# A change to a kernel

A Trainium2 kernel in raw Bass. Each change is traced through the code before it is run; then its result is given, and at the end why.

## The inputs

From the reference program:

~~~python
D_MODEL = 2048
BATCH = 1
SEQ = 256
DEPTH = 1
DEC_BATCH = 8
DEC_SEQ = 8
PAST_LEN = 2048
PAGE_SIZE = 128
N_META = 16
MIX_WIDTH = D_MODEL
GLA_WIDTH = MIX_WIDTH // 2
GLA_HEADS = 4
GLA_DV = GLA_WIDTH // GLA_HEADS
GLA_DK = GLA_DV // 2
GLA_KEY_WIDTH = GLA_HEADS * GLA_DK
GLA_RANK = 16
GLA_GATE_NORM = 16.0
GLA_CHUNK = 64
S5_WIDTH = MIX_WIDTH - GLA_WIDTH
S5_GROUP = 16
S5_GROUPS = S5_WIDTH // S5_GROUP
S5_STATE = 64
N_GROUPS = 4
EXPERTS_PER_GROUP = 8
N_EXPERTS = N_GROUPS * EXPERTS_PER_GROUP
EXPERT_HIDDEN = D_MODEL // 4
TOP_K = 2
EXPERT_BLOCK = 128
EPS = 1e-6
IN_COLS = 2 * GLA_KEY_WIDTH + 2 * GLA_WIDTH + GLA_RANK + S5_WIDTH
kernel_name = 'hymba_gla_s5_hmoe_step'
~~~

The reference program's inputs, by name, type and shape:

~~~text
x_prompt: float32 [1, 256, 2048]
x_sample: float32 [8, 8, 2048]
state_gla: float32 [1, 8, 4, 128, 256]
state_s5_re: float32 [1, 8, 64, 64]
state_s5_im: float32 [1, 8, 64, 64]
meta: float32 [16, 2048]
g_mix: float32 [1, 2048]
w_in: float32 [1, 2048, 4112]
w_gk2: float32 [1, 16, 512]
b_gk: float32 [1, 512]
g_gla: float32 [1, 4, 256]
lam_re: float32 [1, 64, 64]
lam_im: float32 [1, 64, 64]
log_dt: float32 [1, 64]
s5_b_re: float32 [1, 64, 64, 16]
s5_b_im: float32 [1, 64, 64, 16]
s5_c_re: float32 [1, 64, 16, 64]
s5_c_im: float32 [1, 64, 16, 64]
d_skip: float32 [1, 64, 16]
w_glu: float32 [1, 1024, 1024]
b_glu: float32 [1, 1024]
w_out: float32 [1, 2048, 2048]
g_ffn: float32 [1, 2048]
w_rg: float32 [1, 2048, 4]
b_rg: float32 [1, 4]
w_re: float32 [1, 4, 2048, 8]
b_re: float32 [1, 4, 8]
w_gate: float32 [1, 32, 2048, 512]
w_up: float32 [1, 32, 2048, 512]
w_down: float32 [1, 32, 512, 2048]
g_final: float32 [2048]
~~~

## The kernel

This version passes the check below. Parts that the changes do not touch are left out, as marked.

~~~python
import math
from contextlib import ExitStack
import concourse.bass as bass
from concourse import mybir
F32 = mybir.dt.float32
I32 = mybir.dt.int32
U32 = mybir.dt.uint32
BF16 = mybir.dt.bfloat16
ALU = mybir.AluOpType
ACT = mybir.ActivationFunctionType
AX = mybir.AxisListType
D = 2048
KT = D // 128
N_META, SEQ, NSEQ, DSEQ = 16, 256, 8, 8
NPRE = N_META + SEQ
NS = NSEQ * DSEQ
T = NPRE + NS
TO = SEQ + NS
# ... lines 19 to 26 left out
NCS = NS // CL
NCH = NCP + NCS
SPC = CL // DSEQ
NG, EPG, NE, HID = 4, 8, 32, 512
CAP = 32
EPR = 4
SLOTS = EPR * CAP
# ... lines 34 to 40 stand in the diff
MAGIC = 1.5 * 2.0 ** 23
TWO_PI_1 = 6.28125
TWO_PI_2 = 0.0019350051879882812
TWO_PI_3 = 2.0 * math.pi - TWO_PI_1 - TWO_PI_2
BIG = 3.0e38
NO_ROW = 4096
# ... lines 47 to 67 left out
    def sync(self):
        if self.n:
            self.eng.wait_ge(self.sem, self.n)
class Region:
    def __init__(self, arena, start, size):
        self.arena, self.at, self.end = arena, start, start + size
    def take(self, *shape, parts=128):
        n = int(math.prod(shape))
        a = self.arena[0:parts, self.at:self.at + n]
        self.at += n
        assert self.at <= self.end, (self.at, self.end)
        if len(shape) == 1:
            return a
        names = "abcd"[:len(shape)]
        return a.rearrange(f"p ({' '.join(names)}) -> p {' '.join(names)}", **dict(zip(names[1:], shape[1:])))
def bc(ap, axis, n):
    shape = list(ap.shape)
    assert shape[axis] == 1
    shape[axis] = n
    return ap.broadcast_to(shape)
def build(nc, A):
    ctx = ExitStack()
    with ctx:
        def sem(name):
            return ctx.enter_context(nc.semaphore(name))
        arena = ctx.enter_context(nc.sbuf_tensor("arena", [128, ARENA], F32))
        ps = ctx.enter_context(nc.psum_tensor("ps", [128, 8, 512], F32))
        SIZE_A, SIZE_B, SIZE_C, SIZE_D = 24576, 8192, 5120, 12288
        at_b = SIZE_A
        at_c = at_b + SIZE_B
        at_d = at_c + SIZE_C
        at_x = at_d + SIZE_D
        ra = Region(arena, 0, SIZE_A)
        E = ra.take(2, 2, 4 * T)
        E = [E[:, b].rearrange("p r (j t) -> p r j t", j=4) for b in range(2)]
        at_xn = ra.at
        xnT = ra.take(KT, T)
        at_u = ra.at
# ... lines 106 to 108 left out
        at_v = ra.at
        vT = ra.take(2, NCH, H * CL)
        rT = ra.take(8, TO)
        aT = ra.take(T, parts=RANK)
        at_g = ra.at
        bG = ra.take(NCH, H, CL)
        wgk = ra.take(H * DK, parts=RANK)
        wa = ra.take(KT, RANK)
        gmask32 = ra.take(384)
        glu_t = [Region(arena, ra.at - 384, 384).take(TO), Region(arena, at_g - T, T).take(TO)]
        xr = arena[0:XT_ROWS, at_v:at_v + 3 * D].rearrange("p (t d) -> p t d", t=3)
        r = Region(arena, at_g, NCH * H * CL)
        h0 = r.take(2, NSEQ, NJ)
        ah0 = r.take(2, NJ, NSEQ)
        r = Region(arena, 0, at_xn)
        sstate = [r.take(SPC, H, DV), Region(arena, at_xn, 4096).take(SPC, H, DV)]
# ... lines 125 to 129 left out
        o_all = Region(arena, at_u, 2688).take(NCH - 1, DV)
        r = Region(arena, 0, SIZE_A)
        wpiece = [r.take(2048) for _ in range(12)]
        ring = [arena[:, at_b + 4096 * i:at_b + 4096 * (i + 1)] for i in range(2)]
        r = Region(arena, at_b, SIZE_B)
        Psel = r.take(3, SLOTS)
        slot = r.take(SLOTS)
        destf = r.take(3, 2)
        tokf, toki = r.take(3), r.take(3).bitcast(I32)
# ... lines 139 to 144 stand in the diff
        ssq, slotq = r.take(4), r.take(1)
        fold2, x4h = r.take(2, CAP), r.take(EPR)
        r = Region(arena, at_b + D, SIZE_B - D)
        xT = r.take(KT, SLOTS)
        GUs = r.take(HID)
        Hs = r.take(4, CAP)
        HT = r.take(4, CAP)
        xrow = r.take(D)
        rt = Region(arena, at_b + SIZE_B - 1024, 1024)
        mixT = Region(arena, at_c, SIZE_C).take(16, TO)
        hnT = Region(arena, at_c, SIZE_C).take(KT, TO)
        r = Region(arena, at_c, SIZE_C)
        Os = r.take(D)
        slotB, ewtB = r.take(2, TO), r.take(2, TO)
        Wh, Wsel = r.take(2, TO), r.take(TO)
        diag = Region(arena, at_c, D).take(3, 4, 128)
        r = Region(arena, at_c, 8 * TO)
# ... lines 162 to 165 left out
        r = Region(arena, at_c + 8 * TO, 8 * TO)
        Bt = r.take(2, NJ, 16)
        At = r.take(2, NJ, 17)
        r = Region(arena, at_c + 8 * TO, 512)
# ... lines 170 to 172 left out
        r = Region(arena, at_d, SIZE_D)
        eb = r.take(NCH, H, CL)
        en = r.take(NCH, H, CL)
        at_z = r.at
        zT = r.take(8, TO)
        at_S = r.at
        S = r.take(H, DV)
        BT = r.take(2, 8, 128)
        CT = r.take(2, 8, 128)
        at_m = r.at
# ... lines 183 to 187 left out
        pad = Region(arena, at_z, 2560).take(2, 8, 128)
        c_ld = Region(arena, at_S, 1024).take(2, 8, P)
        r = Region(arena, at_d, 2816)
        P1, P2 = r.take(2, T), r.take(2, T)
        Gs = [r.take(2, T), r.take(2, T)]
        ets = Region(arena, at_d, 1344).take(4, 17, 16)
        hrow = Region(arena, at_d, 6144).take(3, D)
        hn = Region(arena, at_d + 6144, 6144).take(3, D)
        r = Region(arena, at_x, ARENA - at_x)
        ident = r.take(128)
# ... lines 198 to 200 left out
        gmix = r.take(KT)
        warm = r.take(1, parts=1)
        at_vec = r.at
        ggla, dsk, bgk, bglu = r.take(8), r.take(8), r.take(H), r.take(8)
        vecs = arena[:, at_vec:at_vec + 28]
        at_x2 = r.at
        Q1 = [r.take(2, T), r.take(2, T)]
        Q2 = r.take(2, T)
        dec = [r.take(T), r.take(T)]
        r = Region(arena, at_x2, 2688)
        Kexp = r.take(H * SPC, 128)
        Vn = [r.take(DV) for _ in range(2)]
        gffn = Region(arena, at_x2, 2688).take(D)
# ... lines 214 to 222 stand in the diff
        ewt = r.take(3, 2)
        slotp = r.take(1)
        slotpi = r.take(1).bitcast(I32)
        ovexp = r.take(EPR * NOP).bitcast(I32)
        novf = r.take(1).bitcast(I32)
        ssum = r.take(16)
        tri, ones = r.take(128), r.take(128)
        iota32 = r.take(NE)
# ... lines 231 to 239 stand in the diff
        tri16, ones16 = r.take(64).bitcast(BF16), r.take(64).bitcast(BF16)
        x4, x1 = r.take(3, NG), r.take(3, 1)
        u2 = [r.take(3, 2) for _ in range(6)]
        u1 = [r.take(3, 1) for _ in range(6)]
        cnt, ov, ovc, t32 = r.take(NE), r.take(NE), r.take(NE), [r.take(NE), r.take(NE)]
        novb = r.take(NE)
        logT = Region(arena, at_b + D, 2 * TO).take(2, TO, parts=NL)
        ovcmp = r.take(EPR * NOP, NE)
        ovf = r.take(EPR * NOP)
        hjunk = Region(arena, at_d + 6144 + 1024, 256).take(256)
        xss = Region(arena, at_g + 1024, 16).take(2, 3)
# ... lines 251 to 316 left out
        ffn_loaded = sem("ffn_loaded")
        wr_ready = sem("wr_ready")
# ... lines 319 to 323 left out
        logits_done = sem("logits_done")
# ... lines 325 to 333 left out
        p_step, p_half = sem("p_step"), sem("p_half")
        p_ready = sem("p_ready")
        x_turned = sem("x_turned")
        hn_stored = sem("hn_stored")
        xrow_cleared = sem("xrow_cleared")
        rows_named, row_known, rows_loaded = sem("rows_named"), sem("row_known"), sem("rows_loaded")
# ... lines 340 to 358 left out
        gfinX_loaded = sem("gfinX_loaded")
# ... lines 360 to 376 left out
        TR = [128, 128, 64]
        BU = [(2, 3), (5, 6)]
        (LR, LI, LDT, DT, X, TH, N_, R_, T1, T2, CARG, MAG, SI, CO, ABR, ABI, DEN, RDEN, FR, FI) = range(20)
# ... lines 380 to 385 left out
        hn_rows = nc.dram_tensor("hn_rows", (TO, D), F32, kind="Internal").ap()
# ... lines 387 to 392 left out
        def _(sp):
# ... lines 394 to 413 left out
            sp.dma_start(ldt_ld, A["log_dt"][0].rearrange("(j g) -> j g", g=2)).then_inc(ldt_loaded, 16)
            for r_, name in enumerate(("lam_re", "lam_im")):
                sp.dma_start(lam_ld[:, r_, :], A[name][0].rearrange("(j g) p -> j (g p)", g=2)).then_inc(lam_loaded, 16)
            sp.dma_start(xr[0:N_META, 0, :], A["meta"]).then_inc(x_loaded[0], 16)
# ... lines 418 to 433 left out
            sp.dma_start(wgk, A["w_gk2"][0]).then_inc(small_loaded, 16)
# ... lines 435 to 447 left out
            def expert_weights(e, first, pieces):
                for j in pieces[::2]:
# ... lines 450 to 455 left out
                    if first is not None:
                        sp.wait_ge(weights_used, 12 * first + (used - 12))
# ... lines 458 to 461 left out
            sp.dma_start(A["new_gla_prompt"][0, 0].rearrange("h k v -> k h v"), S).then_inc(s_stored, 16)
# ... lines 463 to 485 left out
            for t in range(3):
                sp.wait_ge(fin_ready, t + 1)
                sp.dma_start(outs[t], hn[0:TR[t], t, :]).then_inc(y_stored, 16)
            sp.wait_ge(y_scattered, 32)
        @block.gpsimd
        def _(pool):
# ... lines 492 to 500 left out
            keep(ident, [[1, 128]], 0, -1).then_inc(ident_made, 1)
# ... lines 502 to 633 left out
            e2 = [(pr(T1), pr(T2)), (pr(X), pr(TH))]
            st.sync()
            st(gp.tensor_copy(Bt[:, 0, :, 1:2], e[0].unsqueeze(2)))
            st(gp.tensor_copy(Bt[:, 1, :, 1:2], e[1].unsqueeze(2)))
            for lvl, (tab, w) in enumerate([(Bt, 2), (Bt, 4), (Bt, 8), (At, 1), (At, 2), (At, 4), (At, 8), (At, 16)]):
                n = e2[lvl % 2]
                cmul(tuple(x.unsqueeze(2) for x in n), tuple(x.unsqueeze(2) for x in e), e, 1)
# ... lines 641 to 662 left out
            for r_, name in enumerate(("re", "im")):
                pool.dma_start(A[f"new_s5_{name}_prompt"].rearrange("l b (j g) p -> (l b j) (g p)", g=2),
                               hlT[0:NJ, 3 * r_, :]).then_inc(stores, 16)
                dst = A[f"new_s5_{name}_sample"].rearrange("l b (j g) p -> (l b j) (g p)", g=2)
# ... lines 667 to 671 left out
            pool.dma_start(hrow[:, 0, :], A["x_prompt"][0, 0:128, :]).then_inc(res_loaded, 16)
            pool.dma_start(hrow[:, 1, :], A["x_prompt"][0, 128:256, :]).then_inc(res_loaded, 16)
            pool.dma_start(hrow[0:NS, 2, :], A["x_sample"].rearrange("b t d -> (b t) d")).then_inc(res_loaded, 16)
            pool.wait_ge(stores, 6 * 16)
            pool.dma_start(gffn, A["g_ffn"].broadcast_to([128, D])).then_inc(ffn_loaded, 16)
# ... lines 677 to 695 stand in the diff
            st(gp.iota(toki, pattern=[[-128, 3]], base=NO_ROW, channel_multiplier=-1))
            st.sync()
            st(gp.affine_select(out=tri, in_=tri, compare_op=ALU.is_ge, fill=0.0, base=-1, pattern=[[1, 128]],
                                channel_multiplier=-1))
# ... lines 700 to 705 stand in the diff
            st.sync()
            pool.sem_inc(rconst, 1)
            for x in range(2):
                st(gp.tensor_tensor(fold2[:, x], ident[:, 2 * CAP * x:2 * CAP * x + CAP],
                                    ident[:, 2 * CAP * x + CAP:2 * CAP * x + 2 * CAP], ALU.add))
            st(gp.tensor_copy(slotL.rearrange("p (x s) -> p x s", x=4), bc(sloti[:, SLOTS - CAP:SLOTS].unsqueeze(1), 1, 4)))
            st(gp.tensor_scalar(slotq, slotp, float(SLOTS * (NROUND - 1)), None, ALU.add))
            st(gp.tensor_tensor(x4h, hmask, iota32[:, 0:EPR], ALU.mult))
            st.sync()
            st(gp.tensor_scalar(slotL, slotL, float(SLOTS * (NROUND - 1)), None, ALU.add))
            st(gp.tensor_tensor(fold.rearrange("p (x s) -> p x s", x=4), bc(fold2[:, 0:1], 1, 4), bc(fold2[:, 1:2], 1, 4),
# ... lines 717 to 721 left out
            pool.sem_inc(rconst, 1)
            for t in range(3):
                pool.wait_ge(hn_ready, t + 1)
                pool.dma_start(hn_rows[128 * t:128 * t + TR[t], :], hn[0:TR[t], t, :]).then_inc(hn_stored, 16)
            pool.dma_start(gfin, A["g_final"].rearrange("(a d) -> a d", a=1).broadcast_to([128, D])).then_inc(gfin_loaded, 16)
# ... lines 727 to 738 stand in the diff
                                        bounds_check=TO - 1, oob_is_err=False).then_inc(rows_loaded, 16)
            pool.wait_ge(rows_ready, 2)
            pool.wait_ge(y_stored, 48)
            pool.wait_ge(yq_final, 1)
            pool.indirect_dma_start(out=A["y_prompt"].rearrange("b t (x d) -> (b t x) d", x=4),
                                    out_offset=bass.IndirectOffsetOnAxis(ap=row_p, axis=0), in_=yq, in_offset=None,
                                    bounds_check=4 * SEQ - 1, oob_is_err=False).then_inc(y_scattered, 16)
            pool.indirect_dma_start(out=A["y_sample"].rearrange("b t (x d) -> (b t x) d", x=4),
                                    out_offset=bass.IndirectOffsetOnAxis(ap=row_s, axis=0), in_=yq, in_offset=None,
                                    bounds_check=4 * NS - 1, oob_is_err=False).then_inc(y_scattered, 16)
        @block.scalar
        def _(act):
            sc = nc.scalar
            st = Steps(act, act_steps)
            act.dma_start(gmix, A["g_mix"][0].rearrange("(p k) -> p k", k=KT)).then_inc(gmix_loaded, 16)
            act.dma_start(vec_ld[0:8], A["g_gla"][0].rearrange("h (m p) -> (h m) p", p=128)).then_inc(vec_loaded, 16)
            act.dma_start(vec_ld[8:16], A["d_skip"][0].rearrange("(c g) x -> c (g x)", g=8)).then_inc(vec_loaded, 16)
            act.dma_start(vec_ld[16:20], A["b_gk"][0].rearrange("(h p) -> h p", p=128)).then_inc(vec_loaded, 16)
            act.dma_start(vec_ld[20:28], A["b_glu"][0].rearrange("(c p) -> c p", p=128)).then_inc(vec_loaded, 16)
            act.wait_ge(ident_made, 1)
            def load_table(func):
                st.sync()
                st(sc.activation(warm, ident[0:1, 0:1], func))
            load_table(ACT.Sqrt)
            def square(t):
                act.wait_ge(x_loaded[t], (32, 16, 32)[t])
                ejunk = arena[0:XT_ROWS, D * t:D * t + D]
# ... lines 766 to 787 left out
            sc.activation(pr(MAG), pr(X), ACT.Exp).then_inc(trig_ready, 1)
# ... lines 789 to 806 left out
            def evacuate(p):
# ... lines 808 to 832 left out
                elif kind == "r":
                    sc.activation(rT[:, i, :], src[:, 0:TO], ACT.Silu).then_inc(proj_read, 1)
                else:
                    if i >= 2:
                        act.wait_ge(mix_s5, i - 1)
                    sc.activation(glu_t[i % 2], src[:, 0:TO], ACT.Sigmoid, bias=bglu[:, i:i + 1]).then_inc(proj_read, 1)
# ... lines 839 to 902 left out
            for i in range(8):
                for t in range(3):
# ... lines 905 to 907 left out
                    sc.activation(hjunk[0:TR[t]], hrow[0:TR[t], t, 256 * i:256 * i + 256], ACT.Square,
                                  accum_out=ssp[0:TR[t], t, i:i + 1]).then_inc(h_ss, 1)
            act.wait_ge(h_rstd, 1)
            sc.activation(ssum[:, 0:3], ssum[:, 0:3], ACT.Sqrt).then_inc(h_rstd, 1)
            for n in range(12):
                t, g_ = n // 4, n % 4
                act.wait_ge(hn_turned, n + 1)
                sc.activation(hnT[:, 4 * g_:4 * g_ + 4, 128 * t:128 * t + TR[t]],
                              ps[:, XB[n % 4], 0:4 * TR[t]].rearrange("p (k t) -> p k t", k=4), ACT.Copy).then_inc(hnT_ready, 1)
            load_table(ACT.Exp)
            act.wait_ge(logits_done, 1)
            sc.activation(logT[:, 1], ps[64:64 + NL, 7, 0:TO], ACT.Copy).then_inc(logitsT_ready, 1)
# ... lines 920 to 923 left out
            def expert(m, i, inputs, last=False):
# ... lines 925 to 936 left out
                for x in range(2):
                    sc.activation(Os[CAP * i:CAP * i + CAP, 512 * x:512 * x + 512],
                                  ps[CAP * x:CAP * x + CAP, 6 + i % 2, :], ACT.Copy).then_inc(out_a, 1)
# ... lines 940 to 963 left out
            def token_root(t):
# ... lines 965 to 968 left out
                sc.activation(ssum[0:TR[t], 8 + t:9 + t], ssum[0:TR[t], 8 + t:9 + t], ACT.Sqrt).then_inc(fin_rstd[t], 1)
# ... lines 970 to 988 left out
        def _(dve):
            ve = nc.vector
            st = Steps(dve, dve_steps)
            def root_inverse(t):
                v = xss[0:XT_ROWS, 0, t:t + 1]
                dve.wait_ge(xn_sq, t + 1)
                ve.tensor_scalar(v, v, 1.0 / D, EPS, ALU.mult, ALU.add).then_inc(xn_mean, 1)
# ... lines 996 to 1001 left out
            ve.tensor_copy(ldt_x, bc(ldt_ld.unsqueeze(2), 2, P)).then_inc(ldt_spread, 1)
# ... lines 1003 to 1008 left out
            for n in range(12):
                t, g = n // 4, n % 4
                dve.wait_ge(xn_turned, n + 1)
                ve.tensor_tensor(xnT[:, 4 * g:4 * g + 4, XT_ROWS * t:XT_ROWS * t + XT_ROWS],
                                 ps[:, XB[n % 4], 0:4 * XT_ROWS].rearrange("p (k t) -> p k t", k=4),
                                 bc(gmix[:, 4 * g:4 * g + 4].unsqueeze(2), 2, XT_ROWS), ALU.mult).then_inc(xn_ready, 1)
# ... lines 1015 to 1036 left out
            def forward(j):
# ... lines 1038 to 1051 left out
                first = P1[:, :, NPRE:T:DSEQ]
# ... lines 1053 to 1060 left out
            def rotate_back(j):
                c, q = j // 4, j % 4
                cs, sn = (bc(E[c % 2][:, r_:r_ + 1, q, :], 1, 2) for r_ in range(2))
                g_, q1 = Gs[j % 2], Q1[j % 2]
# ... lines 1065 to 1075 left out
            def read_y(c):
                dve.wait_ge(h_used, 4 * (c + 1))
                dve.wait_ge(vec_ready, 1)
                ve.scalar_tensor_tensor(out=zT[:, c, :], in0=uT[:, c, N_META:T], scalar=dsk[:, c:c + 1],
                                        in1=ps[:, YB[c % 2], 0:TO], op0=ALU.mult, op1=ALU.add).then_inc(y_read, 1)
# ... lines 1081 to 1119 left out
            ve.tensor_tensor(bp, bc(lastp, 2, CL), bp, ALU.subtract).then_inc(gate_b, 1)
            ve.tensor_tensor(bs, bc(lasts, 2, DSEQ), bs, ALU.subtract).then_inc(gate_b, 1)
# ... lines 1122 to 1181 left out
            st(ve.tensor_tensor(rT, rT, bc(ggla.unsqueeze(2), 2, TO), ALU.mult))
# ... lines 1183 to 1193 left out
            for i in range(8):
                for t in range(3):
# ... lines 1196 to 1199 left out
                    else:
                        d_ = hrow[0:NS, t, 256 * i:256 * i + 128]
                        st(ve.tensor_tensor(d_, d_, ps[0:NS, OB[i % 2][t], 0:128], ALU.add))
                        d_ = hrow[0:NS, t, 256 * i + 128:256 * i + 256]
                        ve.tensor_tensor(d_, d_, ps[NS:2 * NS, OB[i % 2][t], 0:128], ALU.add).then_inc(h_added, 1)
            dve.wait_ge(rconst, 1)
            st(ve.tensor_copy(tri16, tri))
            st(ve.tensor_copy(ones16, ones))
            dve.wait_ge(h_ss, 24)
            for t in range(3):
                st(ve.tensor_reduce(ssum[0:TR[t], t:t + 1], ssp[0:TR[t], t, :], AX.X, ALU.add))
            st.sync()
            ve.tensor_scalar(ssum[:, 0:3], ssum[:, 0:3], 1.0 / D, EPS, ALU.mult, ALU.add).then_inc(h_rstd, 1)
            dve.wait_ge(h_rstd, 2)
# ... lines 1214 to 1220 stand in the diff
                                        in1=gffn[rr], op0=ALU.mult, op1=ALU.mult).then_inc(hn_ready, 1)
            dve.wait_ge(logitsT_ready, 1)
            ve.tensor_tensor(logT[:, 0], logT[:, 1], ps[0:NL, 7, 0:TO], ALU.add).then_inc(logitsT_ready, 1)
            dve.wait_ge(logits_turned, 1)
            for t in range(3):
# ... lines 1226 to 1267 stand in the diff
            st(ve.tensor_reduce(u1[0], x4, AX.X, ALU.add))
            st(ve.tensor_scalar(u1[1], x1, 1.0, None, ALU.add))
            st.sync()
            st(ve.tensor_tensor(u1[2], u1[0], u1[1], ALU.mult))
            st.sync()
            st(ve.reciprocal(ewt[:, :, 0:1], u1[2]))
# ... lines 1274 to 1300 stand in the diff
            st(ve.tensor_scalar(u2[1], u2[1], float(NE - 1), float(CAP), ALU.add, ALU.mult))
            st.sync()
            st(ve.tensor_tensor(u2[1], u2[1], u2[2], ALU.mult))
            st.sync()
            st(ve.tensor_tensor(u2[3], u2[3], u2[1], ALU.add))
            st.sync()
            ve.tensor_copy(destf, u2[3]).then_inc(dest_ready, 1)
            st.sync()
            st(ve.tensor_tensor(ovcmp[0:1], bc(ovc[0:1, :].unsqueeze(1), 1, EPR * NOP),
                                bc(iota32[0:1, 0:EPR * NOP].unsqueeze(2), 2, NE), ALU.is_le))
            st(ve.tensor_scalar(novb[0:1], ovc[0:1, NE - 1:NE].broadcast_to([1, NE]), 1.0 / EPR, None, ALU.mult))
            st.sync()
            st(ve.tensor_reduce(ovf[0:1], ovcmp[0:1], AX.X, ALU.add))
            st(ve.tensor_tensor(novb[0:1], novb[0:1], iota32[0:1], ALU.is_gt))
            st.sync()
            st(ve.tensor_scalar(ovf[0:1], ovf[0:1], float(NE - 1), None, ALU.min))
            st(ve.tensor_reduce(ov[0:1, 0:1], novb[0:1], AX.X, ALU.add))
            st.sync()
            st(ve.tensor_copy(ovexp[0:1], ovf[0:1]))
            st(ve.tensor_copy(novf[0:1], ov[0:1, 0:1]))
            st.sync()
            dve.sem_inc(small_done, 1)
            def to_diagonals():
                for t in range(3):
                    for k in range(4):
                        src = (destf, ewt)[k // 2][0:TR[t], t, k % 2:k % 2 + 1]
                        ve.tensor_scalar(diag[0:TR[t], t, k, 0:TR[t]], ident[0:TR[t], 0:TR[t]], src, None, ALU.mult)\
                            .then_inc(diag_ready, 1)
            def spread_copies():
                for i, dst in enumerate((slotB, ewtB)):
                    dve.wait_ge(spread_done, i + 1)
                    ve.tensor_copy(dst, ps[:, 4 + 2 * i:6 + 2 * i, 0:TO]).then_inc(spread_copied, 1)
            def way_back(m, column=slotp):
                if isinstance(m, int) and m == 0:
                    dve.wait_ge(spread_copied, 2)
                elif column is not slotp:
                    dve.wait_ge(wsel_ready, m)
                    dve.wait_ge(sc_done, 6 * m)
                else:
                    dve.wait_ge(whalf, m)
                    ve.tensor_scalar(slotp, slotp, float(SLOTS), None, ALU.add).then_inc(wstep, 1)
# ... lines 1342 to 1344 left out
                ve.scalar_tensor_tensor(out=Wh, in0=slotB, scalar=column, in1=ewtB, op0=ALU.is_equal, op1=ALU.mult)\
# ... lines 1346 to 1348 left out
            def add_part(m, i, last=False):
# ... lines 1350 to 1352 left out
                d_ = hrow[0:TR[t], t, 1024 * j:1024 * j + 1024]
                ve.tensor_tensor(d_, d_, ps[0:TR[t], b_:b_ + 2, :].rearrange("p b c -> p (b c)"), ALU.add)\
                    .then_inc(last_added if last else sc_added, 1)
            def expert(m, i, inputs, ahead=None, sel=None, column=slotp):
                n, first = EPR * m + i, isinstance(m, int) and m == 0
                back = i == 0 and not first
                if i == 0 and inputs is not None:
                    x_parts(inputs)
                    if sel is not None:
                        select(sel)
                    if first:
                        to_diagonals()
                if back:
                    for x in range(5):
                        add_part(m - 1, x)
# ... lines 1368 to 1374 stand in the diff
                dve.wait_ge(silu_ready, n + 1)
                ve.tensor_tensor(HT, Hs, gate_up(i)[:, :, 1, :], ALU.mult)\
                    .then_inc(hid_ready, 1)
                if back:
                    add_part(m - 1, 5)
                if first and not i:
# ... lines 1381 to 1383 left out
                elif sel is not None:
                    select(sel)
                dve.wait_ge(weights_used, 12 * (n + 1))
                if not first:
                    dve.wait_ge(sc_done, 6 * m)
                for x in range(2, 4):
                    ve.tensor_copy(Os[CAP * i:CAP * i + CAP, 512 * x:512 * x + 512],
                                   ps[CAP * x:CAP * x + CAP, 6 + i % 2, :]).then_inc(out_b, 1)
            def x_parts(m):
                for i in (1, 3):
# ... lines 1394 to 1403 stand in the diff
                for t in range(3):
# ... lines 1405 to 1411 stand in the diff
            expert(0, 3, 1, None, 2)
            with dve.Fori(1, NROUND - 2) as m:
                expert(m, 0, None, m + 1)
                expert(m, 1, None)
                expert(m, 2, None)
                expert(m, 3, m + 1, None, m + 2)
            expert(NROUND - 2, 0, None, NROUND - 1)
            for i in range(1, EPR):
                expert(NROUND - 2, i, None, None, NROUND if i == EPR - 1 else None)
            dve.wait_ge(whalf, NROUND - 1)
            ve.tensor_scalar(slotp, slotp, float(SLOTS), None, ALU.add).then_inc(wskip, 1)
            dve.wait_ge(wskip, 1)
            n_over = dve.value_load(novf[0:1, 0:1], min_val=0, max_val=NOP)
            with dve.Fori(0, NOP) as o:
                with dve.If(n_over > o):
                    expert(o + (NROUND - 1), 0, o + (NROUND - 1), None, o + (NROUND + 1))
                    for i in range(1, EPR):
                        expert(o + (NROUND - 1), i, None)
                dve.nop()
            dve.wait_ge(gfin_loaded, 16)
            def last_norm(t):
                rr = slice(0, TR[t])
                x_ = ssum[rr, 8 + t:9 + t]
                dve.wait_ge(fin_rstd[t], 1)
                ve.tensor_scalar(x_, x_, 1.0 / D, EPS, ALU.mult, ALU.add).then_inc(fin_ss[t], 1)
# ... lines 1437 to 1441 left out
            m_last = n_over + (NROUND - 1)
# ... lines 1443 to 1445 left out
            ve.tensor_reduce(wrow, Wsel, AX.X, ALU.add).then_inc(wrow_ready, 1)
            expert(m_last, 1, None)
            dve.wait_ge(p_ready, 3 * (m_last + 2))
            for t in range(3):
                ve.tensor_scalar(Psel[:, t], slotL, destf[:, t, 0:1], None, ALU.is_equal).then_inc(p_half, 1)
            dve.wait_ge(p_half, 3 * (m_last + 3))
            for t in range(3):
                ve.scalar_tensor_tensor(out=Psel[:, t], in0=slotL, scalar=destf[:, t, 1:2], in1=Psel[:, t],
                                        op0=ALU.is_equal, op1=ALU.add).then_inc(p_ready, 1)
# ... lines 1455 to 1457 left out
            add_part(m_last, 1, True)
            add_part(m_last, 2, True)
            last_norm(0)
            add_part(m_last, 3, True)
# ... lines 1462 to 1468 stand in the diff
            ve.tensor_tensor(rowf, rowf, xcol, ALU.add).then_inc(rowf_ready, 1)
            dve.wait_ge(rowf_ready, 2)
            ve.tensor_copy(row_p, rowf).then_inc(rows_ready, 1)
            ve.tensor_scalar(rowc, rowf, 4.0 * SEQ, 4.0 * NO_ROW, ALU.is_lt, ALU.mult).then_inc(rowf_ready, 1)
# ... lines 1473 to 1488 left out
            ve.tensor_scalar(ssq[:, 1:2], ps[:, 1, 2:3], 1.0 / D, EPS, ALU.mult, ALU.add).then_inc(yq_root, 1)
# ... lines 1490 to 1497 left out
        def _(pe):
            te = nc.tensor
            pe.wait_ge(ident_made, 1)
            pe.wait_ge(lam_loaded, 32)
            for r_ in range(2):
                te.transpose(ps[:, 4, NJ * r_:NJ * r_ + NJ], lam_ld[:, r_, :], ident[0:NJ, 0:NJ])
            pe.wait_ge(ldt_spread, 1)
            te.transpose(ps[:, 4, 2 * NJ:3 * NJ], ldt_x.rearrange("j g p -> j (g p)"), ident[0:NJ, 0:NJ])
            pe.wait_ge(vec_loaded, 64)
            te.transpose(ps[:, 4, 3 * NJ:3 * NJ + 28], vec_ld, ident[0:28, 0:28]).then_inc(prm_turned, 1)
# ... lines 1508 to 1658 left out
            for c in range(NCH - 1):
                pe.wait_ge(o_scaled, c + 1)
                for hf in range(2):
# ... lines 1662 to 1664 left out
                    te.transpose(ps[:, XB[n % 4], 0:128], o_all[:, c, 128 * hf:128 * hf + 128], ident).then_inc(o_turned, 1)
            pe.wait_ge(mix_s5, 8)
            pe.wait_ge(mix_gla, 2 * (NCH - 1))
            for i in range(8):
# ... lines 1669 to 1671 left out
                for t in range(3):
                    if i >= 2:
                        pe.wait_ge(h_added, 3 * (i - 2) + t + 1)
                    for m in range(16):
                        if t < 2:
                            mm = te.matmul(ps[:, OB[i % 2][t], 0:256], mixT[:, m, 128 * t:128 * t + 128], w[:, m, :],
                                           start=(m == 0), stop=(m == 15))
                        else:
                            for x in range(2):
                                mm = te.matmul(ps[NS * x:NS * x + NS, OB[i % 2][t], 0:128], mixT[:, m, SEQ:TO],
# ... lines 1682 to 1684 left out
            for n in range(12):
                t, g_ = n // 4, n % 4
# ... lines 1687 to 1689 left out
                for k in range(4):
                    mm = te.transpose(ps[:, XB[n % 4], TR[t] * k:TR[t] * k + TR[t]], hn[0:TR[t], t, 4 * g_ + k:D:KT],
                                      ident[0:TR[t], 0:TR[t]])
                mm.then_inc(hn_turned, 1)
            pe.wait_ge(hnT_ready, 12)
            for k in range(KT):
                mm = te.matmul(ps[64 * (k % 2):64 * (k % 2) + NL, 7, 0:TO], Wr[:, k, :], hnT[:, k, :],
                               start=(k < 2), stop=(k >= KT - 2))
            mm.then_inc(logits_done, 1)
            pe.wait_ge(logitsT_ready, 2)
            for t in range(3):
                mm = te.transpose(ps[0:TR[t], 4, NL * t:NL * t + NL], logT[:, 0, 128 * t:128 * t + TR[t]], ident[0:NL, 0:NL])
            mm.then_inc(logits_turned, 1)
# ... lines 1703 to 1709 stand in the diff
                pe.wait_ge(p_ready, 3 * (sel + 1))
                for i in quarters:
                    if i == 2:
                        pe.wait_ge(xT_a, 2 * m + 1)
                    if i == 3:
                        pe.wait_ge(xT_b, 2 * m + 1)
                    for k in range(4):
                        for t in range(3):
# ... lines 1718 to 1737 stand in the diff
                for k in range(4):
                    for t in range(3):
                        mm = te.matmul(ps[:, 4 + k, 128 * t:128 * t + TR[t]], ones[0:TR[t], :],
                                       diag[0:TR[t], t, k, 0:TR[t]], start=True, stop=True)
                    if k % 2:
                        mm.then_inc(spread_done, 1)
            def add_back(m, i, last=False):
                t, j = i // 2, i % 2
                b_ = 2 if last and i % 2 else 4
                rows = slice(0, SLOTS - CAP if last else SLOTS)
# ... lines 1748 to 1758 left out
                for x in range(2):
                    mm = te.matmul(ps[0:TR[t], b_ + x, :], Wsel[rows, 128 * t:128 * t + TR[t]],
                                   Os[rows, 1024 * j + 512 * x:1024 * j + 512 * x + 512], start=True, stop=True)
                mm.then_inc(sc_done, 1)
            def take_rows(m):
                pe.wait_ge(p_ready, 3 * (m + 3))
                for t in range(3):
                    te.matmul(ps[:, 1, 0:1], Psel[0:TR[t], t, :], tokf[0:TR[t], t:t + 1], start=(t == 0), stop=(t == 2))
                pe.wait_ge(wrow_ready, 1)
                pe.wait_ge(rconst, 2)
                te.matmul(ps[:, 1, 1:2], fold[SLOTS - CAP:SLOTS, :], wrow[SLOTS - CAP:SLOTS], start=True, stop=True)\
                  .then_inc(rows_named, 1)
                pe.wait_ge(last_added, 6)
                for t in range(3):
                    for x in range(4):
                        mm = te.matmul(ps[CAP * x:CAP * x + CAP, 6, :], Psel[0:TR[t], t, CAP * x:CAP * x + CAP],
                                       hrow[0:TR[t], t, 512 * x:512 * x + 512], start=(t == 0), stop=(t == 2))
                mm.then_inc(hsel_done, 1)
            def expert(m, i, inputs, ahead=None, rows_of=None):
                n, first = EPR * m + i, isinstance(m, int) and m == 0
                back = i == 0 and not first
# ... lines 1780 to 1786 stand in the diff
                    elif i == 0 and inputs is not None:
                        gather(inputs, range(4), inputs + 1)
                    pe.wait_ge(xT_a, 2 * m + 2)
                    pe.wait_ge(xT_b, 2 * m + 2)
                if last:
                    for x in range(4):
                        add_back(m, x, True)
                for q in range(4):
# ... lines 1795 to 1801 left out
                    for k in range(2):
                        for x in range(4):
                            up, at = x // 2, 2 * k + x % 2
                            mm = te.matmul(ps[CAP * x:CAP * x + CAP, 0, :], xT[:, 4 * q + at, CAP * i:CAP * i + CAP],
                                           wpiece[4 * (q // 2) + 2 * up + q % 2][:, HID * at:HID * at + HID],
                                           start=(q == 0 and k == 0), stop=(q == 3 and k == 1))
                        if k == 1:
                            mm.then_inc(weights_used, 2)
                        if back and q in (1, 2):
                            add_back(m - 1, 2 * (q - 1) + k)
# ... lines 1812 to 1818 stand in the diff
                    add_back(m - 1, 4)
                elif i and inputs is not None:
                    turn_rows(inputs)
                if ahead is not None:
                    name_rows(ahead)
# ... lines 1824 to 1826 left out
                for k in range(4):
                    at = 256 * (i % 2) + 2 * CAP * k
                    mm = te.matmul(ps[:, 1, at:at + 2 * CAP], GUs[:, k:HID:4], fold2.rearrange("p x t -> p (x t)"),
# ... lines 1830 to 1836 left out
                elif not first or i >= 2:
                    pe.wait_ge(out_a, 2 * (n - 1))
                    pe.wait_ge(out_b, 2 * (n - 1))
                for k in range(4):
                    if k % 2 == 0:
                        pe.wait_ge(piece_loaded[8 + k], 16 * (n + 1))
                    for x in range(4):
                        mm = te.matmul(ps[CAP * x:CAP * x + CAP, 6 + i % 2, :], HT[:, k, :],
# ... lines 1845 to 1851 left out
            with pe.Fori(1, NROUND - 2) as m:
# ... lines 1853 to 1856 left out
            expert(NROUND - 2, 0, None, NROUND - 1)
            for i in range(1, EPR):
                expert(NROUND - 2, i, None)
# ... lines 1860 to 1870 left out
            te.matmul(ps[:, 1, 2:3], fold, ssq[:, 0:1], start=True, stop=True).then_inc(yq_folded, 1)
# ... lines 1872 to 1893 left out
~~~

## The check

Each version is built for the chip and then run in the instruction-level simulator with its race detector on. The run must end, and the outputs must be finite and agree with the reference within bounds. A version can fail by a data race, a semaphore race, a deadlock, NaN or inf, wrong values, a read of memory that it has not written, or a refusal by the build. The simulator fills memory that was never written with NaN and refuses most reads of bytes that still belong to an earlier tile.

## Change 1, to the kernel above

~~~diff
--- before.py
+++ after.py
@@ -34,7 +34,8 @@
 NA = 2 * TO
 NOVF = (NA - 1) // (CAP + 1)
 NROUND = NE // EPR
-NL = NG + NE
+GPAD = 8
+NL = GPAD + NE
 NOP = (NOVF + EPR - 1) // EPR
 EPS = 1e-6
 OFF_Q, OFF_K, OFF_V, OFF_R, OFF_A, OFF_U = 0, 512, 1024, 2048, 3072, 3088
@@ -139,6 +140,8 @@
         rowid = r.take(1).bitcast(I32)
         fold, slotL = r.take(128), r.take(128)
         hsel, gfinX = r.take(512), r.take(512)
+        Psel2 = Region(arena, at_b + 2048 - 384, 384).take(3, SLOTS)
+        xrow0 = Region(arena, at_c + D, D).take(D)
         yq = Region(arena, at_c + D, 512).take(512)
         xcol, wrow, wq, rowf, rowc = r.take(1), r.take(1), r.take(1), r.take(1), r.take(1)
         row_p, row_s = r.take(1).bitcast(I32), r.take(1).bitcast(I32)
@@ -214,9 +217,9 @@
         gfin = Region(arena, at_x2, 2688).take(D)
         hlT = Region(arena, at_x2, 2688).take(6, 128)
         r = Region(arena, at_x2 + D, 640)
-        Wr = r.take(KT, NG + NE)
-        br = r.take(NG + NE)
-        ssp = r.take(3, 8)
+        Wr = r.take(KT, NL)
+        r = Region(arena, at_x + 128, 128)
+        br, ssp = r.take(NL), r.take(3, 8)
         wrg_ld = Region(arena, at_d + 6144, 64).take(KT, NG)
         wre_ld = Region(arena, at_d + 6208, 512).take(NG, KT, EPG)
         r = rt
@@ -231,9 +234,9 @@
         iota32i = r.take(NE).bitcast(I32)
         sloti = r.take(SLOTS).bitcast(I32)
         r = Region(arena, at_b + D + KT * SLOTS, 2048)
-        Lg = r.take(3, NG + NE)
-        lg8, gmx, gix, gidx = r.take(3, 8), r.take(3, 8), r.take(3, 8).bitcast(U32), r.take(3, 1)
-        ohg, lem, lsel = r.take(3, NG), r.take(3, NG, EPG), r.take(3, 8)
+        Lg = r.take(3, NL)
+        gmx, gix, gidx = r.take(3, 8), r.take(3, 8).bitcast(U32), r.take(3, 1)
+        off, lem, egrp = r.take(3, NE), r.take(3, NE), r.take(NE)
         v8, ix8, eid = r.take(3, 8), r.take(3, 8).bitcast(U32), r.take(3, 2)
         M, Mx = r.take(3, 2, NE), r.take(3, 2, NE)
         M01 = r.take(3 * NE // 2).bitcast(BF16).rearrange("p (t e) -> p t e", t=3)
@@ -677,19 +680,20 @@
             pool.dma_start(wrg_ld, A["w_rg"][0].rearrange("(p k) g -> p k g", k=KT)).then_inc(ffn_loaded, 16)
             pool.dma_start(wre_ld, A["w_re"][0].rearrange("g (p k) e -> p g k e", k=KT)).then_inc(ffn_loaded, 16)
             pool.dma_start(br[:, 0:NG], A["b_rg"].broadcast_to([128, NG])).then_inc(ffn_loaded, 16)
-            pool.dma_start(br[:, NG:], A["b_re"].rearrange("l g e -> l (g e)").broadcast_to([128, NE])).then_inc(ffn_loaded, 16)
+            pool.dma_start(br[:, GPAD:], A["b_re"].rearrange("l g e -> l (g e)").broadcast_to([128, NE])).then_inc(ffn_loaded, 16)
             pool.wait_ge(ffn_loaded, 80)
+            gp.memset(Wr[:, :, NG:GPAD], 0.0).then_inc(wr_ready, 1)
+            gp.memset(br[:, NG:GPAD], -BIG).then_inc(wr_ready, 1)
             gp.tensor_copy(Wr[:, :, 0:NG], wrg_ld).then_inc(wr_ready, 1)
             for g_ in range(NG):
-                gp.tensor_copy(Wr[:, :, NG + EPG * g_:NG + EPG * g_ + EPG], wre_ld[:, g_]).then_inc(wr_ready, 1)
-            pool.wait_ge(wr_ready, 5)
+                gp.tensor_copy(Wr[:, :, GPAD + EPG * g_:GPAD + EPG * g_ + EPG], wre_ld[:, g_]).then_inc(wr_ready, 1)
+            pool.wait_ge(wr_ready, 7)
             st(gp.memset(hn[NS:, 2, :], 0.0))
             st.sync()
             pool.wait_ge(wout_done, 24)
             st(gp.memset(ones, 1.0))
             st(gp.memset(tri, 1.0))
             st(gp.memset(Lg, 0.0))
-            st(gp.memset(lg8, -BIG))
             st(gp.memset(ssum, 1.0))
             st(gp.iota(sloti, pattern=[[1, SLOTS]], base=0, channel_multiplier=0))
             st(gp.iota(slotpi, pattern=[[0, 1]], base=0, channel_multiplier=1))
@@ -700,6 +704,7 @@
             st(gp.iota(iota32i, pattern=[[1, NE]], base=0, channel_multiplier=0))
             st.sync()
             st(gp.tensor_copy(iota32, iota32i))
+            st(gp.tensor_copy(egrp.rearrange("p (g e) -> p g e", g=NG), bc(iota32i[:, 0:NG].unsqueeze(2), 2, EPG)))
             st(gp.tensor_copy(slot, sloti))
             st(gp.tensor_copy(slotp, slotpi))
             st(gp.tensor_copy(tokf, toki))
@@ -727,12 +732,20 @@
             for x in range(4):
                 pool.dma_start(gfinX[CAP * x:CAP * x + CAP], A["g_final"][512 * x:512 * x + 512]
                                .rearrange("(a d) -> a d", a=1).broadcast_to([CAP, 512])).then_inc(gfinX_loaded, 16)
+            pool.wait_ge(logits_done, 1)
+            gp.memset(xrow0, 0.0).then_inc(xrow_cleared, 1)
+            pool.wait_ge(xrow_cleared, 1)
+            pool.wait_ge(hn_stored, 48)
+            pool.wait_ge(row_known, 1)
+            pool.indirect_dma_start(out=xrow0, out_offset=None, in_=hn_rows,
+                                    in_offset=bass.IndirectOffsetOnAxis(ap=rowid, axis=0),
+                                    bounds_check=TO - 1, oob_is_err=False).then_inc(rows_loaded, 16)
             pool.wait_ge(small_done, 1)
             gp.memset(xrow, 0.0).then_inc(xrow_cleared, 1)
-            pool.wait_ge(xrow_cleared, 1)
-            pool.wait_ge(hn_stored, 48)
+            pool.wait_ge(xrow_cleared, 2)
             for m in range(1, NROUND):
-                pool.wait_ge(row_known, m)
+                pool.wait_ge(row_known, m + 1)
+                pool.wait_ge(rows_loaded, 16 * m)
                 pool.wait_ge(x_turned, 4 * m)
                 pool.indirect_dma_start(out=xrow, out_offset=None, in_=hn_rows,
                                         in_offset=bass.IndirectOffsetOnAxis(ap=rowid, axis=0),
@@ -1214,7 +1227,7 @@
             st(ve.reciprocal(ssum[:, 4:7], ssum[:, 0:3]))
             st.sync()
             dve.wait_ge(ffn_loaded, 80)
-            dve.wait_ge(wr_ready, 5)
+            dve.wait_ge(wr_ready, 7)
             for t in range(3):
                 rr = slice(0, TR[t])
                 ve.scalar_tensor_tensor(out=hn[rr, t, :], in0=hrow[rr, t, :], scalar=ssum[rr, 4 + t:5 + t],
@@ -1226,42 +1239,31 @@
                 rr = slice(0, TR[t])
                 st(ve.tensor_tensor(Lg[rr, t, :], ps[rr, 4, NL * t:NL * t + NL], br[rr], ALU.add))
             st.sync()
-            st(ve.tensor_copy(lg8[:, :, 0:NG], Lg[:, :, 0:NG]))
-            st.sync()
             for t in range(3):
-                st(ve.max(gmx[:, t, :], lg8[:, t, :]))
+                st(ve.max(gmx[:, t, :], Lg[:, t, 0:GPAD]))
             st.sync()
             for t in range(3):
-                st(ve.max_index(gix[:, t, :], gmx[:, t, :], lg8[:, t, :]))
+                st(ve.max_index(gix[:, t, :], gmx[:, t, :], Lg[:, t, 0:GPAD]))
             ve.tensor_tensor(x4, Lg[:, :, 0:NG], bc(gmx[:, :, 0:1], 2, NG), ALU.subtract).then_inc(ex_in, 1)
             st.sync()
             st(ve.tensor_copy(gidx, gix[:, :, 0:1]))
             st.sync()
-            st(ve.tensor_tensor(ohg, bc(iota32[:, 0:NG].unsqueeze(1), 1, 3), bc(gidx, 2, NG), ALU.is_equal))
-            st.sync()
             for t in range(3):
-                st(ve.tensor_tensor(lem[:, t], Lg[:, t, NG:].rearrange("p (g e) -> p g e", g=NG),
-                                    bc(ohg[:, t, :].unsqueeze(2), 2, EPG), ALU.mult))
+                st(ve.tensor_scalar(off[:, t], egrp, gidx[:, t], -BIG, ALU.not_equal, ALU.mult))
+            st.sync()
+            st(ve.tensor_tensor(lem, Lg[:, :, GPAD:], off, ALU.add))
             st.sync()
             for t in range(3):
-                st(ve.tensor_reduce(lsel[:, t, :], lem[:, t].rearrange("p g e -> p e g"), AX.X, ALU.add))
+                st(ve.max(v8[:, t, :], lem[:, t, :]))
             st.sync()
             for t in range(3):
-                st(ve.max(v8[:, t, :], lsel[:, t, :]))
-            st.sync()
-            for t in range(3):
-                st(ve.max_index(ix8[:, t, :], v8[:, t, :], lsel[:, t, :]))
+                st(ve.max_index(ix8[:, t, :], v8[:, t, :], lem[:, t, :]))
             ve.tensor_tensor(x1, v8[:, :, 1:2], v8[:, :, 0:1], ALU.subtract).then_inc(ex_in, 1)
             st.sync()
             st(ve.tensor_copy(eid, ix8[:, :, 0:2]))
-            st(ve.tensor_scalar(gidx, gidx, float(EPG), None, ALU.mult))
-            st.sync()
-            st(ve.tensor_tensor(eid, eid, bc(gidx, 2, 2), ALU.add))
             st.sync()
             for k in range(2):
                 st(ve.tensor_tensor(M[:, :, k, :], bc(iota32.unsqueeze(1), 1, 3), bc(eid[:, :, k:k + 1], 2, NE), ALU.is_equal))
-            st.sync()
-            st(ve.memset(M[NS:, 2], 0.0))
             st.sync()
             ve.tensor_tensor(M01, M[:, :, 0, :], M[:, :, 1, :], ALU.add).then_inc(m_ready, 1)
             dve.wait_ge(ex_out, 2)
@@ -1274,27 +1276,37 @@
             st.sync()
             st(ve.tensor_tensor(ewt[:, :, 1:2], ewt[:, :, 0:1], x1, ALU.mult))
             dve.wait_ge(rank_done, 1)
-            st(ve.tensor_copy(cnt, ps[:, 4, 3 * NE:4 * NE]))
-            st.sync()
-            st(ve.tensor_scalar(t32[0], cnt, 1.0, 1.0 / CAP, ALU.max, ALU.mult))
-            st.sync()
-            st(ve.tensor_scalar(t32[1], t32[0], -(CAP + 1) / (2.0 * CAP), MAGIC, ALU.add, ALU.add))
-            st.sync()
-            st(ve.tensor_scalar(ov, t32[1], -MAGIC, None, ALU.add))
-            st.sync()
-            st(ve.tensor_tensor_scan(ovc, ones[:, 0:NE], ov, 0.0, ALU.mult, ALU.add))
             for t in range(3):
                 st(ve.tensor_tensor(Mx[:, t], M[:, t], bc(ps[:, 4, NE * t:NE * t + NE].unsqueeze(1), 1, 2), ALU.mult))
             st.sync()
+            st(ve.tensor_reduce(u2[0], Mx, AX.X, ALU.add))
+            st.sync()
+            st(ve.tensor_scalar(u2[2], u2[0], CAP - 0.5, None, ALU.is_ge))
+            st(ve.scalar_tensor_tensor(out=u2[3], in0=eid, scalar=float(CAP), in1=u2[0], op0=ALU.mult, op1=ALU.add))
+            st.sync()
+            st(ve.scalar_tensor_tensor(out=u2[4], in0=u2[2], scalar=float(NO_ROW), in1=u2[3], op0=ALU.mult, op1=ALU.add))
+            st.sync()
+            for k, to, count in ((0, Psel, p_ready), (1, Psel2, p_half)):
+                for t in range(3):
+                    ve.tensor_scalar(to[:, t], slot, u2[4][:, t, k:k + 1], None, ALU.is_equal).then_inc(count, 1)
+            st(ve.tensor_copy(cnt, ps[:, 4, 3 * NE:4 * NE]))
+            st.sync()
+            st(ve.tensor_scalar(t32[0], cnt, 1.0, 1.0 / CAP, ALU.max, ALU.mult))
+            st.sync()
+            st(ve.tensor_scalar(t32[1], t32[0], -(CAP + 1) / (2.0 * CAP), MAGIC, ALU.add, ALU.add))
+            st.sync()
+            st(ve.tensor_scalar(ov, t32[1], -MAGIC, None, ALU.add))
+            dve.wait_ge(rows_named, 1)
+            ve.tensor_scalar(rowid, ps[:, 3, 0:1], -1.0, float(NO_ROW), ALU.mult, ALU.add).then_inc(row_known, 1)
+            st.sync()
+            st(ve.tensor_tensor_scan(ovc, ones[:, 0:NE], ov, 0.0, ALU.mult, ALU.add))
+            st.sync()
             st(ve.tensor_tensor(ov, ovc, ov, ALU.subtract))
-            st(ve.tensor_reduce(u2[0], Mx, AX.X, ALU.add))
             st.sync()
             for t in range(3):
                 st(ve.tensor_tensor(Mx[:, t], M[:, t], bc(ov.unsqueeze(1), 1, 2), ALU.mult))
-            st(ve.tensor_scalar(u2[2], u2[0], CAP - 0.5, None, ALU.is_ge))
             st.sync()
             st(ve.tensor_reduce(u2[1], Mx, AX.X, ALU.add))
-            st(ve.scalar_tensor_tensor(out=u2[3], in0=eid, scalar=float(CAP), in1=u2[0], op0=ALU.mult, op1=ALU.add))
             st.sync()
             st(ve.tensor_tensor(u2[1], u2[1], eid, ALU.subtract))
             st.sync()
@@ -1368,7 +1380,7 @@
                 dve.wait_ge(weights_used, 12 * n + 8)
                 ve.tensor_copy(GUs, ps[:, 0, :]).then_inc(gu_copied, 1)
                 if ahead is not None:
-                    dve.wait_ge(rows_named, ahead)
+                    dve.wait_ge(rows_named, ahead + 1)
                     ve.tensor_scalar(rowid, ps[:, 3, 0:1], -1.0, float(NO_ROW), ALU.mult, ALU.add).then_inc(row_known, 1)
                 if i and inputs is not None:
                     x_parts(inputs)
@@ -1394,10 +1406,9 @@
                     dve.wait_ge(x_turned, 4 * m + i + 1)
                     ve.tensor_copy(xT[:, 4 * i:4 * i + 4].rearrange("p k t -> p (k t)"), ps[:, 3, :]).then_inc(xT_b, 1)
             def select(m):
-                if not (isinstance(m, int) and m == 0):
-                    dve.wait_ge(p_ready, 3 * m)
-                    ve.tensor_scalar(slot, slot, float(SLOTS), None, ALU.add).then_inc(p_step, 1)
-                    dve.wait_ge(p_step, m)
+                dve.wait_ge(p_ready, 3 * m)
+                ve.tensor_scalar(slot, slot, float(SLOTS), None, ALU.add).then_inc(p_step, 1)
+                dve.wait_ge(p_step, m)
                 for t in range(3):
                     ve.tensor_scalar(Psel[:, t], slot, destf[:, t, 0:1], None, ALU.is_equal).then_inc(p_half, 1)
                 dve.wait_ge(p_half, 3 * m + 3)
@@ -1405,7 +1416,6 @@
                     ve.scalar_tensor_tensor(out=Psel[:, t], in0=slot, scalar=destf[:, t, 1:2], in1=Psel[:, t],
                                             op0=ALU.is_equal, op1=ALU.add).then_inc(p_ready, 1)
             dve.wait_ge(dest_ready, 1)
-            select(0)
             expert(0, 0, 0, 1, 1)
             expert(0, 1, None)
             expert(0, 2, None)
@@ -1462,7 +1472,7 @@
             add_part(m_last, 4, True)
             last_norm(1)
             add_part(m_last, 5, True)
-            dve.wait_ge(rows_named, NROUND)
+            dve.wait_ge(rows_named, NROUND + 1)
             ve.tensor_copy(wq, ps[:, 1, 1:2]).then_inc(wq_ready, 1)
             ve.tensor_scalar(rowf, ps[:, 1, 0:1], -4.0, 4.0 * NO_ROW, ALU.mult, ALU.add).then_inc(rowf_ready, 1)
             dve.wait_ge(rowf_ready, 1)
@@ -1703,7 +1713,7 @@
             pe.wait_ge(m_ready, 1)
             for t in range(4):
                 for t2 in range(min(t + 1, 3)):
-                    mm = te.matmul(ps[:, 4, NE * t:NE * t + NE], tri16 if t2 == t else ones16, M01[:, t2, :],
+                    mm = te.matmul(ps[:, 4, NE * t:NE * t + NE], (tri16 if t2 == t else ones16)[0:TR[t2]], M01[0:TR[t2], t2, :],
                                    start=(t2 == 0), stop=(t2 == min(t, 2)))
             mm.then_inc(rank_done, 1)
             def gather(m, quarters=range(4), sel=0):
@@ -1718,20 +1728,29 @@
                             mm = te.matmul(ps[:, 2 + i % 2, SLOTS * k:SLOTS * (k + 1)], hn[:, t, 4 * i + k:D:KT],
                                            Psel[:, t, :], start=(t == 0), stop=(t == 2))
                     mm.then_inc(x_turned, 1)
+            def name_first_rows():
+                pe.wait_ge(p_ready, 3)
+                for t in range(3):
+                    te.matmul(ps[:, 3, 0:1], Psel[0:TR[t], t, :], tokf[0:TR[t], t:t + 1], start=(t == 0), stop=False)
+                pe.wait_ge(p_half, 3)
+                for t in range(3):
+                    mm = te.matmul(ps[:, 3, 0:1], Psel2[0:TR[t], t, :], tokf[0:TR[t], t:t + 1], start=False, stop=(t == 2))
+                mm.then_inc(rows_named, 1)
             def name_rows(m):
                 pe.wait_ge(p_ready, 3 * (m + 1))
                 for t in range(3):
                     mm = te.matmul(ps[:, 3, 0:1], Psel[0:TR[t], t, :], tokf[0:TR[t], t:t + 1], start=(t == 0), stop=(t == 2))
                 mm.then_inc(rows_named, 1)
-            def turn_rows(m, loads=None):
-                pe.wait_ge(rows_loaded, 16 * m if loads is None else 16 * loads)
-                for i in range(4):
+            def turn_rows(m, loads=None, quarters=range(4)):
+                first = isinstance(m, int) and m == 0
+                pe.wait_ge(rows_loaded, 16 * (m + 1) if loads is None else 16 * (loads + 1))
+                for i in quarters:
                     if i == 2:
                         pe.wait_ge(xT_a, 2 * m + 1)
                     if i == 3:
                         pe.wait_ge(xT_b, 2 * m + 1)
                     for k in range(4):
-                        mm = te.transpose(ps[:, 2 + i % 2, SLOTS * k:SLOTS * (k + 1)], xrow[:, 4 * i + k:D:KT], ident)
+                        mm = te.transpose(ps[:, 2 + i % 2, SLOTS * k:SLOTS * (k + 1)], (xrow0 if first else xrow)[:, 4 * i + k:D:KT], ident)
                     mm.then_inc(x_turned, 1)
             def spread():
                 pe.wait_ge(diag_ready, 12)
@@ -1780,7 +1799,8 @@
                 start = first and not i
                 last = rows_of is not None and i == EPR - 1
                 if start:
-                    gather(0, range(2))
+                    name_first_rows()
+                    turn_rows(0, None, range(2))
                 else:
                     if rows_of is not None and i == 0:
                         turn_rows(m, rows_of)
@@ -1812,7 +1832,7 @@
                         if last and q == 0:
                             add_back(m, 4 + k, True)
                     if start and q < 2:
-                        gather(0, range(2 + q, 3 + q))
+                        turn_rows(0, None, range(2 + q, 3 + q))
                 if start:
                     spread()
                 elif back:
~~~

### Trace

1. Hunks in order.
- Constants: `GPAD = 8`, `NL` 36 to 40.
- New views `Psel2` (at_b+1664..2048) and `xrow0` (at_c+2048..4096).
- `Wr` grows to 16×40; `br`, `ssp` move to at_x+128.
- `lg8`, `ohg`, `lsel` go; `off`, `egrp` come.
- Pool: memsets of pad columns, `wr_ready` 5 to 7; `egrp` copy.
- Pool: a round-0 gather into `xrow0`; waits on `row_known`, `xrow_cleared` shift, and the loop gains one on `rows_loaded`.
- Vector: routing over padded `Lg`; `memset(M[NS:, 2])` removed.
- Vector: early `Psel`/`Psel2` writes on `p_ready`/`p_half`; `rowid` write from bank 3; `select(0)` removed; `rows_named` waits +1.
- PE: rank matmul sliced to `TR[t2]`; `name_first_rows`; `turn_rows(0, ...)` replaces `gather(0, ...)`.

2. Space. `Wr` is 640 words in a region of 640. `br` 40 + `ssp` 24 = 64 of 128. at_x+128 follows `ident`; what lived there (lines 198 to 200) is left out, so its last reader cannot be checked. `Psel2` ends at at_b+2048, where `logT` and `xT` start. Printed takes before it: 384+128+6+6+1+256+1024+7+5+64+4 = 1885 > 1664? `hsel` sits at 781..1293, `gfinX` at 1293..1805. So `Psel2` 1664..2048 overlaps `gfinX` 1664..1805, and also `xcol`..`row_s` (1805..1812), `ssq`, `slotq` (1812..1817), `fold2` (1817..1881), `x4h` (1881..1885). Line 144 could be cut off by the hunk; the sum uses only printed takes, and more takes would only move these by small amounts. This overlap is taken up in step 6.

3. Router. The logits matmul writes partitions 0..39 and 64..103 of bank 7, legal starts. `wr_ready`: 2 memsets + 1 + 4 copies = 7, matching both waits. The `br[:, NG:GPAD]` memset follows `ffn_loaded` 80 and touches columns 4..7 only. Pad logits are 0 + (−3e38), finite. `lem` = logit + (−3e38), finite in fp32. `x1` takes the top two, both inside the chosen group of 8. `max_index` over 32 gives the global expert id. Rows 64..127 of t=2: `Lg` is 0, `gidx` some index among 8 equal zeros; if it were ≥ 4, all of `off` is −BIG, `x1` = 0, still finite. `egrp` reads `iota32i` after `st.sync()`, and is covered by `rconst` 1. `egrp` lies in the region at at_b+4096, like `Lg`, written after `wout_done` 24. The transposes use 3×40 = 120 columns of bank 4.

4. Removed memset. Rank matmul now contracts only `TR[t2]` rows. `name_rows`, `take_rows`, `diag` slice to `TR[t]`. `gather` reads all 128 rows, against `hn[NS:, 2]` set to 0, and `Psel` is finite 0/1, so the product is 0. Closed by `gp.memset(hn[NS:, 2, :], 0.0)`.

5. Counts. `p_ready` reaches 3 and `p_half` 3 from the early loop, as `select(0)` gave. `select(1)` waits `p_ready` 3, `p_step` 1, `p_half` 6. It overwrites `Psel` after `x_parts(0)`, which waits `x_turned`, raised by PE after `name_first_rows`; also Vector waited `rows_named` 1. `rows_named`: 1 first, then `ahead`=1..7 give 2..8, `take_rows` gives 9 = `NROUND + 1`. `row_known`: 1, then 2..8; pool m=1 waits 2, m=7 waits 8. `rows_loaded`: 16 after the first gather; `turn_rows(1)` waits 32; each DMA is issued after the earlier count, so no mixing. `loads + 1` shifts equally.

6. The `Psel2` overlap. Who writes those words, and when? Pool: `fold2[:, x]` is written after `pool.sem_inc(rconst, 1)` (first), along with `slotq`, `x4h`; lines 717 to 721 are left out; then the second `rconst` increment. Then Pool waits `hn_ready` 1..3, issues the `hn_rows` stores, `gfin`, and the four `gfinX` DMAs on `gfinX_loaded`. `gfinX` covers words 1293..1805 on all 128 partitions.
Vector writes `to[:, t]` for `Psel2` after `rank_done`. What has Vector waited on by then: `rconst` 1, `wr_ready` 7, `ffn_loaded`, `logitsT_ready`, `logits_turned`, `ex_out`, `rank_done`. None of these follows the Pool writes of `fold2`, unless PE waited `rconst` 2, which appears only in `take_rows` among the printed lines; none follows `gfinX_loaded`. The new `row_known` chain runs from Vector to Pool, not back. So the `gfinX` DMA writes to words 1664..1805 and the Vector write of `Psel2[:, 0]` (1664..1792) and `Psel2[:, 1]` (1792..1920) have no order. The DMA is issued after `hn_ready` 3; the logits chain also starts from `hn_ready` through PE, with no link to that DMA's semaphore.

7. Check of the offsets in step 2. Region at at_b: `Psel` 384; `slot` 128 → 512; `destf` 6 → 518; `tokf`,`toki` → 524; `rowid` → 525; `fold`, `slotL` → 781; `hsel` → 1293; `gfinX` → 1805. Lines 139 to 144 are all printed in the hunk: rowid, fold, hsel, yq, xcol, row_p. `xcol..rowc` 5 → 1810; `row_p,row_s` → 1812; `ssq`,`slotq` → 1817; `fold2` 64 → 1881; `x4h` → 1885. The sum stands complete. `Psel2` starts at 2048−384 = 1664. The overlap is certain. Besides the unordered writes, `Psel2[:, 1]` overwrites `fold2`, `slotq` and `x4h`, which PE reads in every expert (`fold2.rearrange("p x t -> p (x t)")`), so values would be destroyed too.

8. `xrow0` at at_c+2048..4096. `hnT` spans at_c..+5120; the memset waits `logits_done` 1, after PE's last read. `diag` is 0..1536, clear. `slotB` is 2048..2688, `ewtB` to 3328, `Wh` to 3968. `spread_copies` writes `slotB` and `ewtB`, and `way_back` then `Wh`, after `spread_done`, raised by PE after `turn_rows(0, None, range(3, 4))` in PE order; matmuls complete in program order per the Trainium skill, TensorE: Matmul & The Clock Gate. Closed by that wait. `yq` is used at the end only.

9. `rowid` and bank 3. First write waits `rows_named` 1; pool reads after `row_known` 1. PE's next bank-3 write is quarter 1 of `turn_rows(0)`, after `rows_loaded` 16, which follows `row_known` 1. The second `rowid` write follows `x_parts(0)`, hence the first gather's completion. `name_first_rows` is one group with a single `start`. A slot holds one (token, k), so the two halves add correctly; overflowed tokens get +4096 and match no slot under 128. `xrow_cleared` 1 then 2 are each from one memset.

10. Weighing. Counts, router and `xrow0` close. The one fault is `Psel2` laid over live buffers, `gfinX`, `fold2`, `slotq` and `xcol` among them. The Vector write of `Psel2` has no semaphore chain to the `gfinX` DMAs or to the Pool `fold2` writes, which holds on every schedule, and it comes before any use of the clobbered values. The race detector should report it first; wrong values from a ruined `fold2` would come only later.

Verdict before the run: it fails with a data race (chance of passing: 3 in 100).

### Result

The version failed with a data race.

~~~text
RaceCondition: Single-core race (core 0)
WRITE(arena) without proper synchronization with prior op WRITE(arena) that updates gfinX_loaded to 16, but this WRITE only waited on gfinX_loaded >= 0. The prior op is SDMA packets on SWDGE queue 0 (qPoolDynamic) engines 0,1,2,3,4,5,6,7,8,9,10,11,12,13,14,15 (#18 on engine 0).
Prior Instruction I-832 :  PL DMACopy out=[dt.float32@arena_set+25869:[[53188, 32], [1, 512]]] in=[dt.float32@in_g_final_set:[[0, 32], [1, 512]]] queue=qPoolDynamic mode=Copy oob_is_err=True cce_op=AluOpType.bypass single_packet=False ant_dge_precooked=False  update:S[gfinX_loaded]+=16
Current Instruction I-3077 : DVE TensorScalarPtr out=[dt.float32@arena_set+26240:[[53188, 128], [1, 128]]] in=[dt.float32@arena_set+24960:[[53188, 128], [1, 128]], dt.float32@arena_set+29721:[[53188, 128], [1, 1]]] op0=AluOpType.is_equal reverse0=False op1=AluOpType.bypass reverse1=False apply_transpose=False is_tensor_scalar_addr=False is_scalar_tensor_tensor=False is_tensor_tensor_scan=False negate_second_output=False  update:S[p_half]++1
~~~

## Trying a fix

Step 6 found this fault. I-832, the `gfinX` DMA at arena 25869, shares words with I-3077, the `Psel2[:, 0]` write at 26240, and only `gfinX_loaded` >= 0 was waited on. `Psel2` needs 384 words clear of `gfinX` and `fold2`, such as the tail of C.

~~~diff
--- before.py
+++ after.py
@@ -141,5 +141,5 @@
         fold, slotL = r.take(128), r.take(128)
         hsel, gfinX = r.take(512), r.take(512)
-        Psel2 = Region(arena, at_b + 2048 - 384, 384).take(3, SLOTS)
+        Psel2 = Region(arena, at_c + SIZE_C - 384, 384).take(3, SLOTS)
         xrow0 = Region(arena, at_c + D, D).take(D)
         yq = Region(arena, at_c + D, 512).take(512)
~~~

`Psel2` now takes at_c+4736..5120. `xrow0` ends at 4096 and `Wsel` at 4288. The older tenant `hnT` is last read before `logits_done`, which Scalar waits for before `logitsT_ready`, on which Vector waits. No count changes. The remaining risks are a left-out late view in this tail, the unseen neighbours of `br` and `ssp`, and a fault the race hid; steps 5 and 9 make the last less likely. Chance of passing: 85 in 100.

The patched version passed the check.

The run confirms that the reported race is gone once `Psel2` lies in the tail of C. It does not test the overlap with `fold2` alone, and the patched version was not run on a chip. The patch cures the fault: no wait, count or part of the change is given up. Words at_c+4288..4672, just above `Wsel`, would be free among the printed views too. Left-out views remain unseen.

## Why change 1 failed

The deciding rule comes from the message: an engine's write and the write of a DMA that another engine issues, to the same words, need a semaphore chain from one to the other, and here Vector had waited only for `gfinX_loaded` >= 0. The Trainium skill, DMA: Bandwidth & Descriptors, agrees that only the full completion increment shows that a DMA's data has landed. Before the change no `Psel2` existed, and the first selection went only into `Psel`, which shares no word with those DMAs.

A chip could be harmed too (not run). If the DMAs land first, `gfinX` columns 371..511 are left holding selection flags. If they land last, the first 141 words of `Psel2` hold `g_final` values, which does harm where PE has not yet read them.

The trace in hindsight. Steps 2, 6 and 7 decided it, and the message's addresses confirm their sum. Step 6's list of Vector's waits omits `h_ss` and `h_rstd`, neither of which is shown to follow those Pool writes or DMAs. Step 8 omitted that `xrow0` also covers `Wsel` words 3968..4096. Step 2 left the earlier tenant of at_x+128 open; the patched version keeps that placement and `xrow0`, which settles both for the simulator only. Step 6's "appears only in `take_rows`" and step 8's "`yq` is used at the end only" rested on left-out lines. Step 7's "which PE reads in every expert" is shown only for `fold2`; no reader of `slotq` or `x4h` is printed. The second fault, `Psel2[:, 1]` over `fold2`, `slotq` and `x4h`, was not run alone, and the patched version lacks it.

To carry over. When a change adds a scratch view at a hand-computed arena offset, sum the takes of the region it falls in and name every buffer under it. Then check that none of those buffers holds a value still needed between the view's first write and its last read, and that every access to them is ordered before that write or after that read, including DMA loads issued early for late use.
